# A change to a kernel

A Trainium2 kernel in raw Bass. Each change is traced through the code before it is run; then its result is given, and at the end why.

## The inputs

From the reference program:

~~~python
D_MODEL = 1024
BATCH = 1
SEQ = 256
DEPTH = 2
DEC_BATCH = 8
DEC_SEQ = 8
PAST_LEN = 2048
PAGE_SIZE = 128
GLA_HEADS = 4
GLA_DK = 64
GLA_DV = 128
GLA_LOWRANK = 16
GLA_GATE_NORMALIZER = 16.0
GLA_CHUNK = 16
GDN_HEADS = 4
GDN_DK = 128
GDN_DV = 128
GDN_CHUNK = 64
CONV_W = 4
GDN_CONV_DIM = GDN_HEADS * (2 * GDN_DK + GDN_DV)
MIX_WIDTH = GLA_HEADS * GLA_DV + GDN_HEADS * GDN_DV
D_FF_DENSE = 2816
N_EXPERTS = 8
TOP_K = 2
D_FF_EXPERT = 3584
N_DENSE = (DEPTH + 1) // 2
N_MOE = DEPTH // 2
EPS = 1e-6
_SIZES = (GLA_HEADS * GLA_DK, GLA_HEADS * GLA_DK, GLA_HEADS * GLA_DV, GLA_LOWRANK, GLA_HEADS * GLA_DV,
          GDN_CONV_DIM, GDN_HEADS, GDN_HEADS, GDN_HEADS * GDN_DV)
PROJ_DIM = int(sum(_SIZES))
SPLIT_IDX = tuple(int(s) for s in np.cumsum(_SIZES)[:-1])
kernel_name = 'hymba_gla_gdn_adaln_decoder_step'
~~~

The reference program's inputs, by name, type and shape:

~~~text
x_prompt: float32 [1, 256, 1024]
x_sample: float32 [8, 8, 1024]
c_prompt: float32 [1, 1024]
c_sample: float32 [8, 1024]
state_gla: float32 [2, 8, 4, 64, 128]
state_gdn: float32 [2, 8, 4, 128, 128]
state_conv: float32 [2, 8, 3, 1536]
w_ada: float32 [2, 1024, 6144]
b_ada: float32 [2, 6144]
norm_mix: float32 [2, 1024]
w_in: float32 [2, 1024, 3608]
w_gla_gate: float32 [2, 16, 256]
b_gla_gate: float32 [2, 256]
gla_norm: float32 [2, 128]
w_conv: float32 [2, 4, 1536]
a_log: float32 [2, 4]
dt_bias: float32 [2, 4]
gdn_norm: float32 [2, 128]
w_out: float32 [2, 1024, 1024]
norm_ffn: float32 [2, 1024]
w_ff_gate: float32 [1, 1024, 2816]
w_ff_up: float32 [1, 1024, 2816]
w_ff_down: float32 [1, 2816, 1024]
w_router: float32 [1, 1024, 8]
w_exp_gate: float32 [1, 8, 1024, 3584]
w_exp_up: float32 [1, 8, 1024, 3584]
w_exp_down: float32 [1, 8, 3584, 1024]
w_ada_final: float32 [1024, 2048]
b_ada_final: float32 [2048]
norm_final: float32 [1024]
~~~

## The kernel

This version passes the check below. Parts that the changes do not touch are left out, as marked.

~~~python
from contextlib import ExitStack
import numpy as np
import concourse.bass as bass
from concourse import mybir
ALU = mybir.AluOpType
ACT = mybir.ActivationFunctionType
AX = mybir.AxisListType
F32 = mybir.dt.float32
F32R = mybir.dt.float32r
BF16 = mybir.dt.bfloat16
I32 = mybir.dt.int32
P = 128
D = 1024
KD = D // P
TP, NSEQ, LSEQ = 256, 8, 8
TS = NSEQ * LSEQ
T = TP + TS
DEPTH = 2
NC_ = 1 + NSEQ
GH, GK, GV = 4, 64, 128
NH, NK = 4, 128
CT = 12
CW = 4
LR = 16
GATE_NORM = 16.0
EPS = 1e-6
FD = 2816 // P
NE = 8
FE = 3584
CH = 512
NCH = FE // CH
HALF = KD * CH // 2
SLOTS = 8
PARTS = 5
LEAD = 3
N_ADA = 28
UNITS = 29
AB = 32
N_OUT = 2
SUB = 32
WORK = 14080
BIG = -1.0e30
CAP = P
MAXPASS = -(-T // CAP)
TD = KD * T
FAR = 4096.0
TILES = [(0, P), (P, P), (TP, TS)]
LEVELS = [1, 2, 4, 8, 16, 32, 64]
H_ADA, H_IN, H_OUT, H_GU, H_DN = 8, (UNITS + 1) // 2, 2 * N_OUT, FD, 2 * KD
AT_IN = [H_ADA, H_ADA + H_IN + 3 * H_ADA + H_OUT + H_GU + H_DN]
AT_ADA = [0] + [a + H_IN + H_ADA * i for a in AT_IN for i in range(3)]
AT_OUT = [a + H_IN + 3 * H_ADA for a in AT_IN]
AT_GU = AT_OUT[0] + H_OUT
AT_DN = AT_GU + H_GU
AT_MOE = AT_OUT[1] + H_OUT
GATE, UP, DOWN = range(3)
ORDER = [(GATE, 0), (UP, 0)] + [x for c in range(1, NCH) for x in ((GATE, c), (UP, c), (DOWN, c - 1))] + [(DOWN, NCH - 1)]
PER_E = 2 * len(ORDER)
NG = NE * NCH
def moe_slots():
    for g in range(NG + 1):
        for kind, at in ((GATE, g), (UP, g), (DOWN, g - 1)):
            if 0 <= at < NG:
                yield from ((kind, at, b) for b in range(2))
MOE = list(moe_slots())
SPREAD = [(GATE, 1), (UP, 0), (UP, 1), (DOWN, 0)]
R_SLOTS, R_PARTS = 7, 3
PER_LAYER = {
# ... lines 69 to 79 left out
SM = {}
def _pack(table, names):
    at = 0
    for name, n in names:
        table[name] = (at, n)
        at += n
    return at
N_SM = _pack(SM, [("c", KD * NC_), ("b_ada", 4 * N_ADA), ("nm0", KD), ("nm1", KD), ("nf0", KD), ("nf1", KD), ("nfin", KD)]
             + [(f"{n}{l}", w) for l in range(DEPTH)
                for n, w in (("bg", 2), ("wconv", CT * CW), ("glan", 1), ("gdnn", 1), ("alog", NH), ("dtb", NH))])
CF = {}
N_CF = _pack(CF, [("ident", P), ("ones", P), ("tri", P), ("tri_s", TS), ("strict", P), ("seq", NSEQ), ("block", TS)])
CB = {}
N_CB = _pack(CB, [("level", len(LEVELS) * P), ("neg_u", P), ("neg_us", TS), ("neg_l", P), ("neg_ls", TS),
                  ("iota", P), ("reset", T), ("before", NE * NE)])
def shape_constants():
# ... lines 96 to 99 left out
    def put(dst, table, name, v):
        at, n = table[name]
        dst[:v.shape[0], at:at + n] = v
# ... lines 103 to 117 left out
    put(b, CB, "reset", np.tile(np.where(t < TP, t % P != 0, (t - TP) % LSEQ != 0), (P, 1)))
    e = np.arange(NE)
    put(b, CB, "before", np.tile((e[None, :] < e[:, None]).reshape(-1), (P, 1)))
    return f, b
def mid(ap, n):
    return ap.unsqueeze(1).to_broadcast([ap.shape[0], n, ap.shape[1]])
def last(ap, n):
    return ap.unsqueeze(len(ap.shape)).to_broadcast([*ap.shape, n])
def build(nc, A, O):
    ctx = ExitStack()
    with ctx:
        def sb(name, shape, dt=F32):
            return ctx.enter_context(nc.sbuf_tensor(name, shape, dt))
        def sem(name):
            return ctx.enter_context(nc.semaphore(name))
        B = [ctx.enter_context(nc.psum_tensor(f"bank{i}", [P, 512], F32)) for i in range(8)]
        with ExitStack() as over:
            wlo = over.enter_context(nc.sbuf_tensor("wlo", [P, SLOTS, HALF], F32R))
        raw = sb("raw", [P, SLOTS, HALF])
        whi = sb("whi", [P, PARTS, HALF], F32R)
        xT = sb("xT", [P, KD, T])
# ... lines 139 to 144 left out
        rs = sb("rs", [P, T])
# ... lines 146 to 155 left out
        LG = gAB
# ... lines 157 to 160 left out
        warm = sb("warm", [P, 1])
        flag = sb("flag", [P, 1], I32)
        def overlay(*wanted):
            with ExitStack() as over:
                return [over.enter_context(nc.sbuf_tensor(n, [P, size], dt)) for n, size, dt in wanted]
# ... lines 166 to 171 left out
        _ = sb("region", [P, WORK + 2 * TD])
        hT, hh, hl = (t[:, :].rearrange("p (k t) -> p k t", k=KD) for t in (hT_, hh_, hl_))
        def w(at, n):
            return W[:, at:at + n]
        def v3(ap, a):
            return ap.rearrange("p (a b) -> p a b", a=a)
        def col(name):
            at, n = SM[name]
            return small[:, at:at + n]
        def cst(name, rows=P):
            at, n = CF[name]
            return cf[0:rows, at:at + n]
        def cbf(name, rows=P):
            at, n = CB[name]
            return cb[0:rows, at:at + n]
        ident, ones = cst("ident"), cst("ones")
        TL = 4 * T
        QK, V1, G1, ZT = w(0, TL), w(TL, TL), w(2 * TL, TL), w(3 * TL, TL)
        CV = w(4 * TL, 3 * TL)
        R = 7 * TL
        qk3, v13, g13, zt3, cv3 = v3(QK, 4), v3(V1, 4), v3(G1, 4), v3(ZT, 4), v3(CV, CT)
        LA = v3(w(R, 2 * T), 2)
        R1 = R + 2 * T
        XPW, XSW = TP + CW - 1, LSEQ + CW - 1
        at = R1
        def take(n):
            nonlocal at
            at += n
            assert at <= WORK + TD, at
            return w(at - n, n)
        XP = v3(take(4 * XPW), 4)
        XS = take(4 * NSEQ * XSW).rearrange("p (c s u) -> p c s u", c=4, s=NSEQ)
        OC = take(CT * NC_ * 3).rearrange("p (c s u) -> p c s u", c=CT, s=NC_)
        SC = take(CT * NSEQ * 3).rearrange("p (c s u) -> p c s u", c=CT, s=NSEQ)
        AR = AB + 2 * NH
        LRT = take(T)[0:AB + 2 * NH, :]
        LAE = take(2 * T)
        at = R1
        NJ = [P - SUB * j for j in range(P // SUB)]
        def gla_set():
            gea = take(2 * sum(NJ))
            return [gea, [v3(gea[:, 2 * sum(NJ[:j]):2 * sum(NJ[:j + 1])], 2) for j in range(len(NJ))]]\
                + [v3(take(256), 2) for _ in range(3)]
        GSET = [gla_set()]
        GVT = take(512)
        GKDT = take(256)
        GAT = take(512)
        GS = v3(take(256), 2)
        GVM = v3(take(1024), NSEQ)
        GSS = [v3(w(TL, 1024), NSEQ), v3(take(1024), NSEQ)]
# ... lines 222 to 224 left out
        DS = w(R, NH * NSEQ * NK).rearrange("p (h s v) -> p h s v", h=NH, s=NSEQ)
        at = R + NH * NSEQ * NK
        DSP = v3(take(NH * NK), NH)
        DSET = [[w(512 * i, 512) for i in range(7)] + [take(512), take(512)],
                [w(R + 512 * i, 512) for i in range(8)] + [take(512)]]
        DM, DMB, DT, DY = DSET[0][3], DSET[0][4], DSET[0][5], DSET[0][7]
        D01, D34 = w(0, 1024), w(3 * 512, 1024)
        WQ_AT = (WORK, WORK + NSEQ * P)
        SBANK = ((B[3], B[4]), (B[1], B[2]))
        STATE_AT = (0, 1, 3, 4)
        YBANK, TBANK = ((B[0], B[1]), (B[5], B[6]), (B[0], B[5])), ((B[2], B[4]), (B[3], B[7]), (B[2], B[4]))
        ABANK = B[1]
        RBANK = (B[2], B[3], B[4], B[7])
        SQ = v3(w(4 * TL, TD), KD)
        FAH, FAL = v3(fah_[:, :], FD), v3(fal_[:, :], FD)
        FSG = [rs[:, :], rv[:, :]]
        AROW = w(WORK + TD - CH, CH)
        CBF = w(KD * P, N_CB)
        HTH, HTL, ONEH = (v3(t[:, :], 3) for t in (hth_, htl_, oneh_))
        HGH, HGL = (t[:, :].rearrange("p (e k t) -> p e k t", e=2, k=KD) for t in (hgh_, hgl_))
        EATH, EATL = v3(eath_[:, :], 2), v3(eatl_[:, :], 2)
        at = 2 * 3 * D + 3 * P + 4 * D + 4 * CH
        ONEW = v3(take(3 * P), 3)
        ONEWT = take(T)
        EA = v3(take(2 * CH), 2)
        YE = take(D)
        XE = take(D)
        CMP, CEQ = (w(at - D + 3 * NE * NE * i, 3 * NE * NE).rearrange("p (a b) -> p a b", b=NE) for i in range(2))
        assert at <= WORK + TD
        GAB, GOB = (B[4], B[7]), (B[5], B[0])
        sems = {}
        def S(name):
            if name not in sems:
                sems[name] = sem(name)
            return sems[name]
        def after(eng, name, l, v):
            eng.wait_ge(S(name), PER_LAYER[name] * l + v)
        landed = [S(f"landed{s}") for s in range(SLOTS)]
        def group_of(n):
            for x, at in enumerate(AT_ADA):
                if at <= n < at + H_ADA:
                    return x
        SPLITS = [n for n in range(AT_MOE + len(MOE)) if group_of(n) is None]
        NTH = {n: i for i, n in enumerate(SPLITS)}
        def part(n):
            return NTH[n] % PARTS
        KINDS = [S("e_gate_mm"), S("e_up_mm"), S("e_down_mm")]
# ... lines 272 to 286 left out
        def split_high(ac, n):
            ac.wait_ge(landed[n % SLOTS], 16 * (n // SLOTS + 1))
            if NTH[n] >= PARTS:
                ac.wait_ge(*used(SPLITS[NTH[n] - PARTS]))
            ac.activation(whi[:, part(n), 0:width(n)], raw[:, n % SLOTS, 0:width(n)], ACT.Copy).then_inc(S("w_high"), 1)
        def split_low(ve, n):
            ve.wait_ge(S("w_high"), NTH[n] + 1)
            ve.tensor_tensor(wlo[:, n % SLOTS, 0:width(n)], raw[:, n % SLOTS, 0:width(n)], whi[:, part(n), 0:width(n)],
                             ALU.subtract).then_inc(S("w_low"), 1)
        def width(n):
            return FD * P // 2 if AT_DN <= n < AT_DN + H_DN else HALF
        def parts(n):
            return whi[:, part(n), 0:width(n)], wlo[:, n % SLOTS, 0:width(n)]
        def split_in(pe, n):
            pe.wait_ge(S("w_low"), NTH[n] + 1)
        def levels_of(i):
            return range(7 if i < 2 else 3)
        def at_level(i, v, hs):
            return (4 * v + 2 * i if i < 2 else 28 + 2 * v) + hs + 1
        def at_update(i, v, hs):
            return (4 * (v - 1) + 2 * i if i < 2 else 24 + 2 * (v - 1)) + hs + 1
        class Split:
            def __init__(self, eng, one):
                self.eng, self.one, self.next = eng, one, 0
            def to(self, n):
                while self.next < len(SPLITS) and SPLITS[self.next] <= n:
                    self.one(self.eng, SPLITS[self.next])
                    self.next += 1
        N_FAST = AT_MOE + len(MOE)
        N_SPLIT = len(SPLITS)
        def again(x, j):
            return S("e_gate_mm"), x * PER_E + (2 * NG + j + 1)
        def again_landed(x, j):
            before = len(range(j % R_SLOTS, N_FAST, SLOTS))
            return landed[j % R_SLOTS], x * (16 * PER_E // R_SLOTS) + 16 * (before + j // R_SLOTS + 1)
        def again_high(ac, x, j):
            ac.wait_ge(*again_landed(x, j))
            ac.wait_ge(*again(x, j - R_PARTS))
            ac.activation(whi[:, j % R_PARTS, :], raw[:, j % R_SLOTS, :], ACT.Copy).then_inc(S("w_high"), 1)
        def again_low(ve, x, j):
            ve.wait_ge(S("w_high"), x * PER_E + (N_SPLIT + j + 1))
            ve.tensor_tensor(wlo[:, j % R_SLOTS, :], raw[:, j % R_SLOTS, :], whi[:, j % R_PARTS, :], ALU.subtract)\
              .then_inc(S("w_low"), 1)
        def moe_row(e, kind, c, b):
            return e * PER_E + (2 * ORDER.index((kind, c)) + b)
        class Own:
            def __init__(self, eng, name):
                self.eng, self.name, self.n = eng, name, {}
            def go(self, ins, name=None):
                name = name or self.name
                self.n[name] = self.n.get(name, 0) + 1
                ins.then_inc(S(name), 1)
            def do(self, ins, name=None):
                self.go(ins, name)
                self.eng.wait_ge(S(name or self.name), self.n[name or self.name])
        block = ctx.enter_context(nc.Block())
        def md(base, n=KD):
            return mod[:, base:base + n, :]
        @block.sync
        def _(sp):
            sp.dma_start(small[:, :], A["small"]).then_inc(S("const_in"), 16)
            sp.dma_start(cf[:, :], A["cf"]).then_inc(S("const_in"), 16)
            def load(n, src):
                if n >= SLOTS:
                    sp.wait_ge(*used(n - SLOTS))
                sp.dma_start(raw[:, n % SLOTS, 0:width(n)], src).then_inc(landed[n % SLOTS], 16)
            def load_ada(x, b):
                for g in range(4):
                    load(AT_ADA[x] + 4 * b + g, A["ada"][2 * (4 * x + g) + b, :, :])
            load_ada(0, 0)
            sp.dma_start(xT[:], A["xT"]).then_inc(S("x_in"), 16)
            load_ada(0, 1)
            sp.dma_start(CBF, A["cb"]).then_inc(S("late_in"), 16)
# ... lines 360 to 389 left out
            def store(dst, src, name):
                po.dma_start(dst, src).then_inc(S(name), 16)
                waits.append(name)
# ... lines 393 to 422 left out
        def _(pe):
            def mm(out, lhsT, rhs, start=True, stop=True, **k):
                return pe.matmul(out, lhsT, rhs, start=start, stop=stop, **k)
            def sum_squares(t, sq, j):
                pe.wait_ge(S("sq_norm"), KD * (t - 1) + (j + 1))
                ins = mm(B[0][:, 0:T], ones, sq[:, j, :], j == 0, j == KD - 1)
                if j == KD - 1:
                    ins.then_inc(S("ss_norm"), 1)
            def finish_heads(tag, sq, meanwhile):
                pe.wait_ge(S(f"sq_{tag[0]}"), tag[1])
                q = v3(sq, 4)
                for h in range(4):
                    ins = mm(B[0][32 * h:32 * h + 32, 0:T], ones[:, 0:32], q[:, h, :])
                ins.then_inc(S(f"ss_{tag[0]}"), 1)
                meanwhile()
                pe.wait_ge(S(f"rs_{tag[0]}"), tag[1])
                for h in range(4):
                    ins = mm(RBANK[h][:, 0:T], ident[:, 32 * h:32 * h + 1].to_broadcast([P, P]), rs[:, :])
                ins.then_inc(S(f"rsb_{tag[0]}"), 1)
            def mm3(out, w_high, w_low, x_high, x_low, first, last):
                mm(out, w_high, x_high, first, False)
                mm(out, w_low, x_high, False, False)
                return mm(out, w_high, x_low, False, last)
# ... lines 446 to 460 left out
            def ada_turn(x):
                pe.wait_ge(S("ada_rows"), x + 1)
                for j in range(4):
                    ins = pe.transpose(ABANK[:, j * P:(j + 1) * P], AROW[:, j * P:(j + 1) * P], ident)
                ins.then_inc(S("ada_turned"), 1)
            ada(0, 0, 1, 2, 3)
            for l in range(DEPTH):
# ... lines 468 to 505 left out
                for i, (t0, nt) in enumerate(TILES):
                    _, GE, GKT, GKE, GQD = GSET[i % 2]
# ... lines 508 to 602 left out
                def invert(group):
# ... lines 604 to 606 left out
                    for v in levels_of(group[0]):
                        for i in group:
                            nt = TILES[i][1]
                            DMB, DT, DU, DY = DSET[i % 2][4:8]
# ... lines 611 to 619 left out
                        for i in group if v else ():
                            nt = TILES[i][1]
                            DMB, DT, DU, DY = DSET[i % 2][4:8]
# ... lines 623 to 687 left out
                def sample_state(h):
                    after(pe, "dvm", l, h + 1)
                    if h >= 2:
                        after(pe, "gdn_sstate", l, h - 1)
                    vm = (D01, D34)[h % 2]
                    for c in range(2):
                        ins = mm(SBANK[h % 2][c][:, :], DSET[0][2][0:TS, h * P:(h + 1) * P], vm[0:TS, 512 * c:512 * c + 512])
                    ins.then_inc(S("dss_mm"), 1)
# ... lines 696 to 714 left out
                if l == 0:
                    for u in range(FD):
# ... lines 717 to 721 left out
                        for b in range(2):
                            c = slice(b * P, (b + 1) * P)
                            for k in range(KD):
                                if (u, b) == (0, 0):
                                    pe.wait_ge(S("hl_ff"), k + 1)
                                ins = mm3(B[2 * b + u % 2][:, 0:T], wh[:, k, c], wl[:, k, c], hh[:, k, :], hl[:, k, :],
                                          k == 0, k == KD - 1)
                        ins.then_inc(S("gu_mm"), 1)
                    pe.wait_ge(S("ff_act"), FD)
                    for j in range(KD):
# ... lines 732 to 741 left out
                            ins.then_inc(S("down_mm"), 1)
                        if j >= 2:
                            sum_squares(3, hT, j - 2)
                    for j in (KD - 2, KD - 1):
                        sum_squares(3, hT, j)
            for k in range(KD):
                pe.wait_ge(S("h_norm"), KD * (2 * DEPTH - 1) + (k + 1))
                if k == 0:
                    pe.wait_ge(S("hs_norm"), 2 * DEPTH)
                for i, (t0, nt) in enumerate(TILES):
                    ins = mm(B[0][0:nt, NE * i:NE * (i + 1)], hT[:, k, t0:t0 + nt], wrt[:, k, :], k == 0 and i == 0, k == KD - 1,
                             skip_group_check=True)
            ins.then_inc(S("logits_mm"), 1)
            for i, (t0, nt) in enumerate(TILES):
                for c in range(2):
# ... lines 757 to 759 left out
                    for k in range(4):
                        ins = pe.transpose(B[2 + u % 2][0:nt, k * P:(k + 1) * P], hT[:, 4 * c + k, t0:t0 + nt], ident)
                    ins.then_inc(S("htok_tr"), 1)
            pe.wait_ge(S("sel"), 1)
# ... lines 764 to 774 left out
            def gather(e, c, bank):
                for i, (t0, nt) in enumerate(TILES):
                    f = slice(512 * c, 512 * c + 512)
                    mm(bank[:, :], ONEH[0:nt, i, :], HTH[0:nt, i, f], i == 0, False)
                    ins = mm(bank[:, :], ONEH[0:nt, i, :], HTL[0:nt, i, f], False, i == 2)
                return ins
            def turn_gathered(c, bank):
                for k in range(4):
                    f = 4 * c + k
                    ins = pe.transpose(bank[:, k * P:(k + 1) * P], XE[:, f * P:(f + 1) * P], ident)
                return ins
            def turn_weights(bank):
                for i, (t0, nt) in enumerate(TILES):
                    ins = pe.transpose(bank[:, t0:t0 + nt], ONEW[0:nt, i, :], ident[0:nt, 0:nt])
                return ins
            def turn_act(c, bank):
                for a in range(4):
                    ins = pe.transpose(bank[:, a * P:(a + 1) * P], EA[:, c, a * P:(a + 1) * P], ident)
                return ins
            def scatter(j, bank):
                return mm(bank[:, 0:T], YE[:, j * P:(j + 1) * P], ONEWT)
            def widen(o, x, wh, wl, b):
                for a in range(4):
                    k = 4 * b + a
                    mm(o, HGH[:, x, k, :], wh[:, a, :], k == 0, False)
                    mm(o, HGH[:, x, k, :], wl[:, a, :], False, False)
                    ins = mm(o, HGL[:, x, k, :], wh[:, a, :], False, k == KD - 1)
                return ins
            def narrow(c, x, wh, wl, b):
                for a in range(2):
                    f = slice((2 * b + a) * P, (2 * b + a + 1) * P)
                    xh, xl = EATH[:, x, f], EATL[:, x, f]
                    for q in range(2):
                        o, m = B[6 + q][:, :], slice(512 * q, 512 * q + 512)
                        mm(o, xh, wh[:, a, m], c == 0 and b == 0 and a == 0, False)
                        mm(o, xh, wl[:, a, m], False, False)
                        ins = mm(o, xl, wh[:, a, m], False, c == NCH - 1 and b == 1 and a == 1)
                return ins
# ... lines 813 to 919 left out
        def _(ac):
            own = Own(ac, "act_own")
            def act(out, in_, func, **k):
                return ac.activation(out, in_, func, **k)
            def rsqrt_seed(tag, x=None, y=None):
                x = rv[:, :] if x is None else x
                y = rs[:, :] if y is None else y
                act(warm[:, :], warm[:, :], ACT.Ln, bias=1.0)
                ac.wait_ge(S(f"var_{tag[0]}"), tag[1])
                own.do(act(y, x, ACT.Ln))
                act(y, y, ACT.Exp, scale=-0.5).then_inc(S(f"rs0_{tag[0]}"), 1)
            ac.wait_ge(S("const_in"), 32)
            own.do(act(warm[:, :], small[:, 0:1], ACT.Square))
            act(col("c"), col("c"), ACT.Silu).then_inc(S("cs"), 1)
            high = Split(ac, split_high)
            def ada_rows(x):
                ac.wait_ge(S("ada_mm"), 2 * x + 2)
                act(AROW, ABANK[:, :], ACT.Copy).then_inc(S("ada_rows"), 1)
            def squares(sq, j, ready, v):
                ac.wait_ge(S(ready), v)
                act(sq[:, j, :], xT[:, j, :], ACT.Square).then_inc(S("sq_norm"), 1)
            def norm(t, shift, parts):
                rsqrt_seed(("norm", t))
                if t == 1:
                    ada_rows(0)
                    high.to(AT_IN[0])
                ac.wait_ge(S("hs_norm"), t)
                if parts:
                    act(hh[:, :, TP:], hT[:, :, TP:], ACT.Copy)
                for k in range(KD):
                    ac.wait_ge(S("hx_norm"), KD * (t - 1) + (k + 1))
                    b = md(shift)[:, k, 0:1]
                    if parts:
                        act(hh[:, k, 0:TP], hT[:, k, 0:TP], ACT.Identity, bias=b).then_inc(S("hh"), 1)
                    act(hT[:, k, 0:TP], hT[:, k, 0:TP], ACT.Identity, bias=b).then_inc(S("h_norm"), 1)
            for j in range(KD):
                squares(hT, j, "x_in", 16)
            for l in range(DEPTH):
                if l:
                    high.to(AT_IN[l] + 2)
                norm(2 * l + 1, 48 * l, True)
                high.to(AT_IN[l] + 2)
                x = 3 * l + 1
                dest = [None] * CT + [qk3[:, j, :] for j in range(4)] + [v13[:, j, :] for j in range(4)]\
                    + [g13[:, j, :] for j in range(4)] + [zt3[:, j, :] for j in range(4)]
                wc = v3(col(f"wconv{l}"), CT)
                after(ac, "proj_mm", l, 1)
                act(LRT, B[0][0:AR, 0:T], ACT.Copy).then_inc(S("proj"), 1)
                def exponentials(i):
                    (t0, nt), (GEA, GE, GKT, GKE, GQD) = TILES[i], GSET[i % 2]
                    la = LA[:, :, t0:t0 + nt]
                    after(ac, "gla_arg", l, i + 1)
                    if i < 2:
                        act(GEA, GEA, ACT.Exp)
                        act(GKT[:, :, 0:nt], GKT[:, :, 0:nt], ACT.Exp)
                    else:
                        act(GKT[:, :, 0:nt], la, ACT.Exp, scale=-1.0)
                    act(GKE[:, :, 0:nt], GKE[:, :, 0:nt], ACT.Exp)
                    act(GQD[:, :, 0:nt], la, ACT.Exp).then_inc(S("gla_exp"), 1)
                for u in range(UNITS - 1):
                    bank = B[(u + 1) % 2]
                    after(ac, "proj_mm", l, u + 2)
                    if u < CT:
# ... lines 983 to 987 left out
                        act(XP[:, u % 4, CW - 1:], bank[:, 0:TP], ACT.Copy)
                        act(XS[:, u % 4, :, CW - 1:], v3(bank[:, TP:T], NSEQ), ACT.Copy).then_inc(S("proj"), 1)
                    else:
                        act(dest[u], bank[:, 0:T], ACT.Silu if u >= 20 else ACT.Copy).then_inc(S("proj"), 1)
# ... lines 992 to 996 left out
                    if u == 3:
# ... lines 998 to 1001 left out
                        act(gEA[:, :], col(f"alog{l}"), ACT.Exp)
                        act(v3(gEB[:, :], 3), v3(gAB[:, :], 3)[:, :, NH:2 * NH], ACT.Exp, scale=-1.0).then_inc(S("gact"), 1)
                    if u == 7:
                        after(ac, "zb", l, 1)
                        own.do(act(LAE, w(R, 2 * T), ACT.Abs))
                        own.do(act(LAE, LAE, ACT.Exp, scale=-1.0))
                        act(LAE, LAE, ACT.Ln, bias=1.0).then_inc(S("zl"), 1)
                    if u == 11:
                        after(ac, "gamc", l, 1)
                        act(gEG[:, :], gGC[:, :], ACT.Exp)
                        act(gDK[:, :], gD[:, :], ACT.Exp).then_inc(S("gexp"), 1)
                    if u == 17:
                        exponentials(0)
                for i, (t0, nt) in enumerate(TILES):
# ... lines 1016 to 1022 left out
                    if i < 2:
                        act(hT[:, 0:GH:2, t0:t0 + nt], v3(GOB[0][:, 0:2 * nt], 2), ACT.Copy)
                        act(hT[:, 1:GH:2, t0:t0 + nt], v3(GOB[1][:, 0:2 * nt], 2), ACT.Copy).then_inc(S("gla_o"), 1)
                    else:
                        act(hT[:, 0:GH, t0:t0 + nt], v3(B[5][:, 0:GH * nt], 4), ACT.Copy).then_inc(S("gla_o"), 1)
                ada_rows(x)
                rsqrt_seed(("heads", 2 * l + 1))
                after(ac, "gla_out", l, 48)
                after(ac, "gla_fin", l, 1)
                def prepare(i):
# ... lines 1033 to 1041 left out
                    own.go(act(DX[0:nt, 0:n4], DX[0:nt, 0:n4], ACT.Exp))
                    act(DY[0:nt, 0:n4], DY[0:nt, 0:n4], ACT.Exp).then_inc(S("dmask"), 1)
                    for b, bank in enumerate((B[0], B[4])):
                        after(ac, "dtb", l, 2 * i + b + 1)
# ... lines 1046 to 1048 left out
                    after(ac, "dat", l, i + 1)
                    act(DX[:, 0:n4], B[3][:, 0:n4], ACT.Exp).then_inc(S("drowe"), 1)
                def invert(group):
                    for v in levels_of(group[0])[1:]:
                        for i in group:
                            nt, DY = TILES[i][1], DSET[i % 2][7]
                            for hs in range(2):
                                after(ac, "dy_mm", l, at_level(i, v, hs))
                                act(DY[0:nt, 2 * hs * nt:(2 * hs + 2) * nt], YBANK[i][hs][0:nt, 0:2 * nt],
                                    ACT.Copy).then_inc(S("dy"), 1)
                def finish(i):
                    (t0, nt), (DVB, DKB, DKD, DM, DMB, DT, DU, DY, DX) = TILES[i], DSET[i % 2]
                    n4 = 4 * nt
                    after(ac, "dw_mm", l, i + 1)
                    act(DMB[:, 0:n4], B[5][:, 0:n4], ACT.Copy, scale=-1.0).then_inc(S("dw"), 1)
                    if i == 2:
                        high.to(AT_OUT[l] + 1)
                    after(ac, "dvn_mm", l, i + 1)
                    act(DY, B[6][:, :], ACT.Copy).then_inc(S("dvn"), 1)
                    after(ac, "do_mm", l, i + 1)
                    act(hT[:, GH:, t0:t0 + nt], v3(B[7][:, 0:n4], 4), ACT.Copy).then_inc(S("do"), 1)
                for first in (0, 2):
                    group = (0, 1) if first == 0 else (2,)
# ... lines 1072 to 1076 left out
                for k in range(GH):
                    act(hh[:, k, :], hT[:, k, :], ACT.Copy).then_inc(S("hh"), 1)
                ada_rows(x + 2)
                rsqrt_seed(("heads", 2 * l + 2))
                for h in range(NH):
                    after(ac, "gdn_fin", l, h + 1)
                    act(hh[:, GH + h, :], hT[:, GH + h, :], ACT.Copy).then_inc(S("hh"), 1)
                for j in range(KD):
                    if j % 2:
# ... lines 1086 to 1099 left out
            ac.wait_ge(S("lg_shift"), 1)
            act(lgE[:, :], lgE[:, :], ACT.Exp).then_inc(S("lg_exp"), 1)
            for u in range(6):
                i, c = u // 2, u % 2
# ... lines 1104 to 1106 left out
            def tokens(c, bank):
                return act(XE[:, 512 * c:512 * c + 512], bank[:, :], ACT.Copy)
            def gathered_high(x, c, bank):
                return act(HGH[:, x, 4 * c:4 * c + 4, :], v3(bank[:, :], 4), ACT.Copy)
            def result():
                act(YE[:, 0:512], B[6][:, :], ACT.Copy)
                return act(YE[:, 512:], B[7][:, :], ACT.Copy)
# ... lines 1114 to 1119 left out
            def beside(e, c, kind, b):
                if e < NE - 1 and c in (3, 4) and (kind, b) in ((UP, 0), (DOWN, 0)):
                    v = 2 * e + 3 + kind // 2
                    if c == 3:
                        ac.wait_ge(S("e_gather_mm"), v)
                        tokens(kind // 2, B[5]).then_inc(S("e_tok"), 1)
                    else:
                        ac.wait_ge(S("e_xt_mm"), v)
                        gathered_high((e + 1) % 2, kind // 2, B[5]).then_inc(S("hg_high"), 1)
                if c == 5 and (kind, b) == (UP, 0):
                    ac.wait_ge(S("e_wT_mm"), e + 1)
                    act(ONEWT, B[5][:, 0:T], ACT.Copy).then_inc(S("e_wT"), 1)
# ... lines 1132 to 1176 left out
            for j in range(KD):
                squares(SQ, j, "x_moe", j + 1)
            norm(5, 96, False)
        @block.vector
        def _(ve):
            own = Own(ve, "vec_own")
            do, go = own.do, own.go
            tt, ts, stt, cp = ve.tensor_tensor, ve.tensor_scalar, ve.scalar_tensor_tensor, ve.tensor_copy
            def refine(tag, y, v, t):
                ve.wait_ge(S(f"rs0_{tag[0]}"), tag[1])
                do(tt(t, y, y, ALU.mult))
                do(stt(t, t, -0.5, v, ALU.mult, ALU.mult))
                do(stt(y, t, 1.5, y, ALU.add, ALU.mult))
            def norm(t, shift, scale, ahead=None):
                ve.wait_ge(S("ss_norm"), t)
                do(ts(rv[:, :], B[0][:, 0:T], 1.0 / D, EPS, ALU.mult, ALU.add), "var_norm")
                refine(("norm", t), rs[:, :], rv[:, :], rt[:, :])
                if t == 1:
                    ada_add(0)
                A_, B_ = md(scale), md(shift)
                hs, xs = (v[:, :, TP:].rearrange("p k (s u) -> p k s u", s=NSEQ) for v in (hT, xT))
                do(tt(hT[:, :, TP:], xT[:, :, TP:], mid(rs[:, TP:], KD), ALU.mult))
                do(tt(hs, hs, last(A_[:, :, 1:], LSEQ), ALU.mult))
                go(tt(hs, hs, last(B_[:, :, 1:], LSEQ), ALU.add), "hs_norm")
                for k in range(KD):
                    go(stt(hT[:, k, 0:TP], xT[:, k, 0:TP], A_[:, k, 0:1], rs[:, 0:TP], ALU.mult, ALU.mult), "hx_norm")
                if ahead is not None:
                    low.to(ahead)
            def low_parts(phase, name, tiles=range(KD)):
                for k in tiles:
                    ve.wait_ge(S("hh"), KD * phase + (k + 1))
                    go(tt(hl[:, k, :], hT[:, k, :], hh[:, k, :], ALU.subtract), name)
            def finish_heads(tag, h0, gate, weight, done, sq, each, x, meanwhile=None):
                o = hT[:, h0:h0 + 4, :]
                do(tt(v3(sq, 4), o, o, ALU.mult), f"sq_{tag[0]}")
                if meanwhile:
                    meanwhile()
                ve.wait_ge(S(f"ss_{tag[0]}"), tag[1])
                do(ts(rv[:, :], B[0][:, 0:T], 1.0 / GV, EPS, ALU.mult, ALU.add), f"var_{tag[0]}")
                ada_add(x)
                refine(tag, rs[:, :], rv[:, :], rt[:, :])
                go(cp(rt[:, 0:1], rs[:, 0:1]), f"rs_{tag[0]}")
                do(stt(o, v3(gate, 4), weight, o, ALU.mult, ALU.mult))
                ve.wait_ge(S(f"rsb_{tag[0]}"), tag[1])
                for h in range(4):
                    go(tt(o[:, h, :], o[:, h, :], RBANK[h][:, 0:T], ALU.mult), done if each or h == 3 else None)
            def residual(bank, j, gt, name):
                do(stt(xT[:, j, 0:TP], bank[:, 0:TP], md(gt)[:, j, 0:1], xT[:, j, 0:TP], ALU.mult, ALU.add))
                xs = v3(xT[:, j, TP:], NSEQ)
                do(tt(v3(rt[:, 0:TS], NSEQ), v3(bank[:, TP:T], NSEQ), last(md(gt)[:, j, 1:], LSEQ), ALU.mult))
                do(tt(xs, xs, v3(rt[:, 0:TS], NSEQ), ALU.add), name)
            ve.memset(gAB[:, :], 0.0)
            ve.memset(gGC[:, :], 0.0)
# ... lines 1230 to 1232 left out
            bada = col("b_ada")
            low = Split(ve, split_low)
            def ada_add(x):
                ve.wait_ge(S("ada_turned"), x + 1)
                turned = ABANK[:, :].rearrange("p (j g n) -> p j g n", j=4, g=4)[:, :, :, 0:NC_]
                do(tt(mod[:, 16 * x:16 * x + 16, :].rearrange("p (g j) n -> p j g n", g=4), turned,
                      last(bada[:, 16 * x:16 * x + 16].rearrange("p (g j) -> p j g", g=4), NC_), ALU.add), "ada_done")
                for name, at in (("nm0", 8), ("nf0", 32), ("nm1", 56), ("nf1", 80), ("nfin", 104)):
                    if 16 * x <= at < 16 * x + 16:
                        do(stt(md(at), md(at), 1.0, last(col(name), NC_), ALU.add, ALU.mult))
            ve.wait_ge(S("x_in"), 16)
            for l in range(DEPTH):
                m0 = 48 * l
                norm(2 * l + 1, m0, m0 + 8, AT_IN[l] + 2 if l else AT_IN[l])
                for k in range(KD):
                    ve.wait_ge(S("h_norm"), KD * 2 * l + (k + 1))
                    low_parts(3 * l, "hl_in", (k,))
                if l == 0:
                    low.to(AT_IN[l] + 2)
                    ve.wait_ge(S("late_in"), 32)
                    do(cp(cb[:, :], CBF))
                x = 3 * l + 1
                do(ve.memset(XP[:, :, 0:CW - 1], 0.0), "xp_ready")
                after(ve, "conv_in", l, 16)
                wc = v3(col(f"wconv{l}"), CT)
                for c in range(CT):
                    s = c % 4
                    after(ve, "proj", l, c + 2)
                    do(cp(XS[:, s, :, 0:CW - 1], SC[:, c, :, :]))
                    xs, ys, yp = XS[:, s, :, :], v3(cv3[:, c, TP:], NSEQ), cv3[:, c, 0:TP]
                    for j in range(CW - 1):
                        go(stt(yp, XP[:, s, j:j + TP], wc[:, c, j:j + 1], yp, ALU.mult, ALU.add))
                        do(stt(ys, xs[:, :, j:j + LSEQ], wc[:, c, j:j + 1], ys, ALU.mult, ALU.add))
                    go(cp(OC[:, c, 0, :], XP[:, s, TP:TP + 3]))
                    do(cp(OC[:, c, 1:, :], xs[:, :, LSEQ:LSEQ + 3]), "cv_raw")
# ... lines 1268 to 1285 left out
                    if c == 8:
# ... lines 1287 to 1290 left out
                        for p in range(2):
                            go(ve.tensor_tensor_scan(LAE[:, p * T:(p + 1) * T], cbf("reset"), LA[:, p, :], 0.0, ALU.mult, ALU.add))
                        ve.wait_ge(S("vec_own"), own.n["vec_own"])
                        do(cp(la, LAE), "la")
                    if c == 9:
# ... lines 1296 to 1322 left out
                def operands(i):
# ... lines 1324 to 1330 left out
                    else:
                        go(cp(v3(gEB_[:, :], 2), GQD[:, :, LSEQ - 1:TS:LSEQ]))
                    ve.wait_ge(S("vec_own"), own.n["vec_own"])
                    go(tt(GKT[:, :, 0:nt], GKT[:, :, 0:nt], k, ALU.mult))
                    go(tt(GKE[:, :, 0:nt], GKE[:, :, 0:nt], k, ALU.mult))
# ... lines 1336 to 1398 left out
                def masked(i, v, hs):
                    nt, (DM, DMB) = TILES[i][1], DSET[i % 2][3:5]
                    if v:
                        after(ve, "dy_mm", l, at_level(i, v - 1, hs))
                    c = slice(2 * hs * nt, (2 * hs + 2) * nt)
                    lev = v3(cbf("level", nt), 7)
                    do(tt(v3(DMB[0:nt, c], 2), v3(DM[0:nt, c], 2), mid(lev[:, v, 0:nt], 2), ALU.mult), "dmb")
# ... lines 1406 to 1500 left out
                def sample_values(h):
                    vm = v3((D01, D34)[h % 2], NSEQ)
                    go(tt(vm[0:TS, :, :], mid(DY[0:TS, h * P:(h + 1) * P], NSEQ), last(cst("seq", TS), NK), ALU.mult), "dvm")
                    do(tt(DS[:, h, :, :], DS[:, h, :, :], last(v3(gEL[:, :], 4)[:, h, :], NK), ALU.mult))
                def sample_state(h):
                    after(ve, "dss_mm", l, h + 1)
                    for c in range(2):
                        d = DS[:, h, 4 * c:4 * c + 4, :]
                        go(tt(d, d, v3(SBANK[h % 2][c][:, :], 4), ALU.add), "gdn_sstate" if c else None)
                finish_heads(("heads", 2 * l + 2), 4, ZT, col(f"gdnn{l}"), "gdn_fin", w(4 * TL, TL), True, x + 2,
                             lambda: low_parts(3 * l + 1, "hl_out", range(GH)))
                low_parts(3 * l + 1, "hl_out", range(GH, KD))
                sample_values(0)
                sample_values(1)
                go(cp(rt[:, 0:1], rs[:, 0:1]), "gdn_done")
                for j in range(KD):
                    after(ve, "out_mm", l, j + 1)
                    residual(B[5 + j % 2], j, m0 + 16, "x_mix")
                    if j % 2:
                        low.to(AT_OUT[l] + j // 2 + 2)
                    if j - 1 in STATE_AT:
                        h = STATE_AT.index(j - 1)
                        sample_state(h)
                        if h < 2:
                            sample_values(h + 2)
                norm(2 * l + 2, m0 + 24, m0 + 32, AT_OUT[l] + H_OUT + 2)
                if l == 0:
                    for k in range(KD):
                        ve.wait_ge(S("h_norm"), KD + (k + 1))
                        low_parts(2, "hl_ff", (k,))
                    after(ve, "gdn_state_out", 0, 32)
                    for u in range(FD):
                        e = FSG[u % 2]
                        ve.wait_ge(S("ff_silu"), u + 1)
                        do(tt(e, e, B[2 + u % 2][:, 0:T], ALU.mult))
                        do(cp(FAH[:, u, :], e))
                        do(tt(FAL[:, u, :], e, FAH[:, u, :], ALU.subtract), "ff_act")
                        low.to(AT_GU + u + LEAD)
                    for j in range(KD):
                        ve.wait_ge(S("down_mm"), 2 * j + 2)
                        residual(B[4 + j % 2], j, m0 + 40, "x_ff")
                        if j < KD - 1:
                            low.to(AT_DN + 2 * j + 1 + LEAD)
            ve.wait_ge(S("logits_mm"), 1)
            after(ve, "gdn_state_out", DEPTH - 1, 32)
            go(ve.memset(LG[:, :], 0.0))
            ve.wait_ge(S("vec_own"), own.n["vec_own"])
            go(cp(LG[:, 0:16], B[0][:, 0:16]))
            do(cp(LG[0:TS, 16:24], B[0][0:TS, 16:24]))
# ... lines 1550 to 1568 left out
            for u in range(6):
                i, c = u // 2, u % 2
                nt, f = TILES[i][1], slice(512 * c, 512 * c + 512)
                ve.wait_ge(S("htok_high"), u + 1)
                tt(HTL[0:nt, i, f], B[2 + c][0:nt, :], HTH[0:nt, i, f], ALU.subtract).then_inc(S("htok"), 1)
            ve.wait_ge(S("pos_mm"), 1)
            do(ve.memset(pos[:, :], FAR))
# ... lines 1576 to 1587 left out
            def onehot(col):
                for i, (t0, nt) in enumerate(TILES):
                    ins = ts(ONEH[0:nt, i, :], cbf("iota", nt), pos3[0:nt, i, col], None, ALU.is_equal)
                return ins
            def onehot_weights(col):
                for i, (t0, nt) in enumerate(TILES):
                    ins = ts(ONEW[0:nt, i, :], cbf("iota", nt), pos3[0:nt, i, col], cwp3[0:nt, i, col],
                             ALU.is_equal, ALU.mult)
                return ins
            def gathered_low(x, c, bank):
                h = slice(4 * c, 4 * c + 4)
                return tt(HGL[:, x, h, :], v3(bank[:, :], 4), HGH[:, x, h, :], ALU.subtract)
            def turned_low(x):
                return tt(EATL[:, x, :], B[4][:, :], EATH[:, x, :], ALU.subtract)
            def gated(x, bank):
                return tt(EA[:, x, :], EA[:, x, :], bank[:, :], ALU.mult)
            def scattered(j, bank):
                return tt(hT[:, j, :], hT[:, j, :], bank[:, 0:T], ALU.add)
# ... lines 1606 to 1646 left out
            with ve.If(more > 0):
                ve.wait_ge(S("e_gather_mm"), 2 * NE)
                ve.wait_ge(S("e_wT_mm"), NE)
                with ve.Fori(1, MAXPASS) as r:
                    ts(pos[:, :], pos[:, :], -float(CAP), None, ALU.add).then_inc(S("shifted"), 1)
                    with ve.Fori(0, NE) as e:
                        x = (r - 1) * NE + e
# ... lines 1654 to 1670 left out
                            ve.wait_ge(S("e_sc_mm"), x * KD + (KD * NE + j + 1))
                            scattered(j, B[4]).then_inc(S("e_scatter"), 1)
                ve.wait_ge(S("e_scatter"), MAXPASS * NE * KD)
            for j in range(KD):
                residual(hT[:, j, :], j, 48 + 40, "x_moe")
            norm(5, 96, 104)
            ve.wait_ge(S("h_norm"), KD * 5)
            ve.wait_ge(S("vec_own"), own.n["vec_own"])
            go(cp(rt[:, 0:1], rs[:, 0:1]), "y_done")
def tiles(a):
    *lead, r, c = a.shape
    return np.moveaxis(a.reshape(*lead, r // P, P, c), -2, -3)
def halves(a, width=CH, rows=KD // 2):
    r, c = a.shape
    t = a.reshape(r // P // rows, rows, P, c // width, width).transpose(3, 0, 2, 1, 4)
    return np.ascontiguousarray(t).reshape(-1, P, rows * width)
def columns(v):
    return np.moveaxis(v.reshape(*v.shape[:-1], -1, P), -1, 0)
def lay_out(x):
    f = np.float32
    out = {}
    xs = np.concatenate([x["x_prompt"].reshape(TP, D), x["x_sample"].reshape(TS, D)], 0)
    out["xT"] = tiles(xs.T)
    q, k, v, lr, g, qkv, a, b, z = np.split(x["w_in"], np.cumsum([256, 256, 512, 16, 512, 1536, 4, 4]), axis=-1)
# ... lines 1695 to 1713 left out
    def put(name, val):
        at, n = SM[name]
        sm[:, at:at + n] = val.reshape(P, n)
# ... lines 1717 to 1735 left out
OUTS = {"y": (P, KD, T), "conv": (DEPTH, P, CT, NC_, 3), "gla_p": (DEPTH, P, 2, GV), "gla_s": (DEPTH, 2, P, NSEQ, GV),
        "gdn_p": (DEPTH, P, NH, NK), "gdn_s": (DEPTH, P, NH, NSEQ, NK)}
def kernel(**inputs):
# ... lines 1739 to 1742 left out
    A = {k: nc.dram_tensor(f"in_{k}", v.shape, mybir.dt.from_np(v.dtype), kind="ExternalInput").ap()
         for k, v in arrays.items()}
    O = {k: nc.dram_tensor(f"out_{k}", s, F32, kind="ExternalOutput").ap() for k, s in OUTS.items()}
# ... lines 1746 to 1757 left out
~~~

## The check

Each version is built for the chip and then run in the instruction-level simulator with its race detector on. The run must end, and the outputs must be finite and agree with the reference within bounds. A version can fail by a data race, a semaphore race, a deadlock, NaN or inf, wrong values, a read of memory that it has not written, or a refusal by the build. The simulator fills memory that was never written with NaN and refuses most reads of bytes that still belong to an earlier tile.

## Change 1, to the kernel above

~~~diff
--- before.py
+++ after.py
@@ -745,7 +745,7 @@
                     for j in (KD - 2, KD - 1):
                         sum_squares(3, hT, j)
             for k in range(KD):
-                pe.wait_ge(S("h_norm"), KD * (2 * DEPTH - 1) + (k + 1))
+                pe.wait_ge(S("h_norm"), k + 1)
                 if k == 0:
                     pe.wait_ge(S("hs_norm"), 2 * DEPTH)
                 for i, (t0, nt) in enumerate(TILES):
@@ -924,10 +924,9 @@
             def rsqrt_seed(tag, x=None, y=None):
                 x = rv[:, :] if x is None else x
                 y = rs[:, :] if y is None else y
-                act(warm[:, :], warm[:, :], ACT.Ln, bias=1.0)
+                act(warm[:, :], warm[:, :], ACT.Abs_reciprocal_sqrt, bias=1.0)
                 ac.wait_ge(S(f"var_{tag[0]}"), tag[1])
-                own.do(act(y, x, ACT.Ln))
-                act(y, y, ACT.Exp, scale=-0.5).then_inc(S(f"rs0_{tag[0]}"), 1)
+                act(y, x, ACT.Abs_reciprocal_sqrt).then_inc(S(f"rs0_{tag[0]}"), 1)
             ac.wait_ge(S("const_in"), 32)
             own.do(act(warm[:, :], small[:, 0:1], ACT.Square))
             act(col("c"), col("c"), ACT.Silu).then_inc(S("cs"), 1)
@@ -945,13 +944,14 @@
                     high.to(AT_IN[0])
                 ac.wait_ge(S("hs_norm"), t)
                 if parts:
-                    act(hh[:, :, TP:], hT[:, :, TP:], ACT.Copy)
+                    act(hh[:, :, TP:], hT[:, :, TP:], ACT.Copy).then_inc(S("hh_sample"), 1)
                 for k in range(KD):
                     ac.wait_ge(S("hx_norm"), KD * (t - 1) + (k + 1))
                     b = md(shift)[:, k, 0:1]
                     if parts:
                         act(hh[:, k, 0:TP], hT[:, k, 0:TP], ACT.Identity, bias=b).then_inc(S("hh"), 1)
-                    act(hT[:, k, 0:TP], hT[:, k, 0:TP], ACT.Identity, bias=b).then_inc(S("h_norm"), 1)
+                    else:
+                        act(hT[:, k, 0:TP], hT[:, k, 0:TP], ACT.Identity, bias=b).then_inc(S("h_norm"), 1)
             for j in range(KD):
                 squares(hT, j, "x_in", 16)
             for l in range(DEPTH):
@@ -1187,21 +1187,35 @@
                 do(tt(t, y, y, ALU.mult))
                 do(stt(t, t, -0.5, v, ALU.mult, ALU.mult))
                 do(stt(y, t, 1.5, y, ALU.add, ALU.mult))
-            def norm(t, shift, scale, ahead=None):
+            def norm(t, shift, scale, ahead=None, phase=None, name=None):
+                A_, B_ = md(scale), md(shift)
+                hs, xs = (v[:, :, TP:].rearrange("p k (s u) -> p k s u", s=NSEQ) for v in (hT, xT))
+                if t > 1:
+                    do(tt(hs, xs, last(A_[:, :, 1:], LSEQ), ALU.mult))
+                if ahead is not None:
+                    low.to(ahead)
                 ve.wait_ge(S("ss_norm"), t)
                 do(ts(rv[:, :], B[0][:, 0:T], 1.0 / D, EPS, ALU.mult, ALU.add), "var_norm")
                 refine(("norm", t), rs[:, :], rv[:, :], rt[:, :])
                 if t == 1:
+                    do(tt(hT[:, :, TP:], xT[:, :, TP:], mid(rs[:, TP:], KD), ALU.mult))
                     ada_add(0)
-                A_, B_ = md(scale), md(shift)
-                hs, xs = (v[:, :, TP:].rearrange("p k (s u) -> p k s u", s=NSEQ) for v in (hT, xT))
-                do(tt(hT[:, :, TP:], xT[:, :, TP:], mid(rs[:, TP:], KD), ALU.mult))
-                do(tt(hs, hs, last(A_[:, :, 1:], LSEQ), ALU.mult))
+                    do(tt(hs, hs, last(A_[:, :, 1:], LSEQ), ALU.mult))
+                else:
+                    do(tt(hT[:, :, TP:], hT[:, :, TP:], mid(rs[:, TP:], KD), ALU.mult))
                 go(tt(hs, hs, last(B_[:, :, 1:], LSEQ), ALU.add), "hs_norm")
-                for k in range(KD):
-                    go(stt(hT[:, k, 0:TP], xT[:, k, 0:TP], A_[:, k, 0:1], rs[:, 0:TP], ALU.mult, ALU.mult), "hx_norm")
-                if ahead is not None:
-                    low.to(ahead)
+                for k in range(KD + 1):
+                    if k < KD:
+                        go(stt(hT[:, k, 0:TP], xT[:, k, 0:TP], A_[:, k, 0:1], rs[:, 0:TP], ALU.mult, ALU.mult), "hx_norm")
+                    if name is None:
+                        continue
+                    if k == 1:
+                        ve.wait_ge(S("hh_sample"), t)
+                        go(tt(hl[:, :, TP:], hT[:, :, TP:], hh[:, :, TP:], ALU.subtract))
+                    if k:
+                        ve.wait_ge(S("hh"), KD * phase + k)
+                        go(stt(hl[:, k - 1, 0:TP], hT[:, k - 1, 0:TP], B_[:, k - 1, 0:1], hh[:, k - 1, 0:TP],
+                               ALU.add, ALU.subtract), name)
             def low_parts(phase, name, tiles=range(KD)):
                 for k in tiles:
                     ve.wait_ge(S("hh"), KD * phase + (k + 1))
@@ -1213,10 +1227,10 @@
                     meanwhile()
                 ve.wait_ge(S(f"ss_{tag[0]}"), tag[1])
                 do(ts(rv[:, :], B[0][:, 0:T], 1.0 / GV, EPS, ALU.mult, ALU.add), f"var_{tag[0]}")
-                ada_add(x)
                 refine(tag, rs[:, :], rv[:, :], rt[:, :])
                 go(cp(rt[:, 0:1], rs[:, 0:1]), f"rs_{tag[0]}")
                 do(stt(o, v3(gate, 4), weight, o, ALU.mult, ALU.mult))
+                ada_add(x)
                 ve.wait_ge(S(f"rsb_{tag[0]}"), tag[1])
                 for h in range(4):
                     go(tt(o[:, h, :], o[:, h, :], RBANK[h][:, 0:T], ALU.mult), done if each or h == 3 else None)
@@ -1243,10 +1257,7 @@
             ve.wait_ge(S("x_in"), 16)
             for l in range(DEPTH):
                 m0 = 48 * l
-                norm(2 * l + 1, m0, m0 + 8, AT_IN[l] + 2 if l else AT_IN[l])
-                for k in range(KD):
-                    ve.wait_ge(S("h_norm"), KD * 2 * l + (k + 1))
-                    low_parts(3 * l, "hl_in", (k,))
+                norm(2 * l + 1, m0, m0 + 8, AT_IN[l] + 2 if l else None, 3 * l, "hl_in")
                 if l == 0:
                     low.to(AT_IN[l] + 2)
                     ve.wait_ge(S("late_in"), 32)
@@ -1523,11 +1534,8 @@
                         sample_state(h)
                         if h < 2:
                             sample_values(h + 2)
-                norm(2 * l + 2, m0 + 24, m0 + 32, AT_OUT[l] + H_OUT + 2)
+                norm(2 * l + 2, m0 + 24, m0 + 32, AT_OUT[l] + H_OUT + 2, 2, "hl_ff" if l == 0 else None)
                 if l == 0:
-                    for k in range(KD):
-                        ve.wait_ge(S("h_norm"), KD + (k + 1))
-                        low_parts(2, "hl_ff", (k,))
                     after(ve, "gdn_state_out", 0, 32)
                     for u in range(FD):
                         e = FSG[u % 2]
@@ -1674,7 +1682,7 @@
             for j in range(KD):
                 residual(hT[:, j, :], j, 48 + 40, "x_moe")
             norm(5, 96, 104)
-            ve.wait_ge(S("h_norm"), KD * 5)
+            ve.wait_ge(S("h_norm"), KD * 2)
             ve.wait_ge(S("vec_own"), own.n["vec_own"])
             go(cp(rt[:, 0:1], rs[:, 0:1]), "y_done")
 def tiles(a):
~~~

### Trace

1. The diff, hunk by hunk.
- PE router loop: the `h_norm` wait drops from `KD * (2 * DEPTH - 1) + (k + 1)` to `k + 1`.
- `rsqrt_seed`: Ln then Exp becomes one `Abs_reciprocal_sqrt`; touches `warm`, `rs`, `rv`.
- ACT `norm`: new `hh_sample` increment; the in-place shift of `hT[:, k, 0:TP]` and its `h_norm` increment run only when `parts` is false.
- DVE `norm`: new scale write into `hT[:, :, TP:]` and `low.to(ahead)`, both before the `ss_norm` wait; the `hl` split is folded into the loop.
- `finish_heads`: `ada_add(x)` moves later.
- Two `norm` call sites lose their `h_norm`/`low_parts` loops; the final wait becomes `KD * 2`.

2. `h_norm` counts. In the printed ACT code `norm(2 * l + 1, 48 * l, True)` now adds nothing for t = 1 and 3, and `norm(5, 96, False)` adds 8. The call for t = 2 and 4 is in left-out lines. The router needs only hT at t = 4, and hl at t = 2 is fed through `hh`, so consistency asks for parts true at t = 2 and false at t = 4. Then t = 4 gives 1..8, matching `k + 1`, and t = 5 ends at 16, matching `KD * 2`.

3. `hh_sample` and `hh`. With parts calls at t = 1, 2, 3 the sample count is 1, 2, 3, equal to the wait `hh_sample >= t`. For `hh`, each phase is 8: layer 0 input gives 1..8, heads give 9..16, feed-forward gives 17..24, layer 1 input gives 25..32. The new wait `KD * phase + k` with phase 0, 2, 3 and k = 1..8 lands on 1..8, 17..24, 25..32. These agree.

4. Arithmetic of the folded split. ACT writes hh = hT + b. DVE writes hl = (hT + B_) - hh by `stt(..., ALU.add, ALU.subtract)`, which is what the old shift and subtraction gave. At k = 0 only hT[:, 0] is issued; at k = 1 the sample part and part 0; at k = 8 only part 7. ACT and DVE both only read hT there. Does anything printed still need the shifted hT prompt columns in parts norms? The projections and feed-forward use hh and hl, so none is seen.

5. `rsqrt_seed`. Wait on `var_*`, one activation from `rv` to `rs`, increment `rs0_*`. The dropped intermediate wait protected only the Ln-to-Exp pair, which is gone. `refine` still does one Newton step. The Trainium skill names Rsqrt and Reciprocal as inaccurate; it does not say how this function behaves, so no fault is drawn from it.

6. `finish_heads`. `ada_add(x)` reads ABANK = B[1]. RBANK is B[2], B[3], B[4], B[7], so the PE broadcast that may now run beside it uses other banks. `ada_turned >= x + 1` does not depend on `rs_heads` in the printed `ada_turn`. Its `mod` writes use `do`, so later DVE readers are behind them.

7. DVE `norm`, early `low.to(ahead)`. For t = 3, `ahead` is AT_IN[1] + 2, and ACT runs `high.to(AT_IN[l] + 2)` before `norm(3, ...)`, so the w_high it needs does not depend on `var_norm`. For t = 2 and 4 the matching `high.to` stands in left-out lines; undecided.

8. DVE `norm`, early write. The new line is `do(tt(hs, xs, last(A_[:, :, 1:], LSEQ), ALU.mult))` under `if t > 1`, ahead of `ve.wait_ge(S("ss_norm"), t)`. `hs` is hT[:, 0..7, 256:320]. Formerly every write of hT in `norm` stood after that wait. Who uses hT while `ss_norm` is pending?
- t = 1: branch not taken; squares go to hT but the write follows the wait.
- t = 5: squares go to `SQ`, that is w(4 * TL, TD). The earlier readers of hT, `residual(hT[:, j, :], ...)`, run on DVE itself with `do`. Closed.
- t = 2 and 4: the squares' buffer is in left-out lines; undecided.
- t = 3: PE runs `sum_squares(3, hT, j - 2)` inside the down loop and `sum_squares(3, hT, j)` for j = 6, 7. The square buffer is hT itself.

9. The t = 3 case by hand. `sum_squares` reads `sq[:, j, :]`, all 320 columns, after `sq_norm >= 8 * 2 + j + 1`, and increments `ss_norm` to 3 only at j = 7. The squares come from ACT's `act(sq[:, j, :], xT[:, j, :], ACT.Square)`; the call site for t = 3 is left out, but PE's read fixes the buffer as hT.
   On DVE the last trip is `residual(B[5], 7, m0 + 40, "x_ff")`, with no `low.to` since j = KD - 1. Then l = 1 starts with `norm(3, 48, 56, ...)`, whose first instruction writes hT[:, 0..7, 256:320].
   Square 7 needs xT[:, 7, :] finished, which is the final `x_ff` increment, made by the instruction just before this write. So square 7 on ACT, and PE's read of it, run beside the DVE write.

10. Is there a line that orders them? The DVE instructions between `x_ff` and the write hold only their own wait on `x_ff`, a DVE increment. No wait on `sq_norm` or `ss_norm` stands before it; `ss_norm >= 3` comes after. DVE's earlier `down_mm >= 16` waits cover PE matmuls before `sum_squares(3, hT, 6)` and `(3, hT, 7)`, which PE issues after the down loop. So the PE reads of hT[:, 6..7, 256:320] and the DVE write of those bytes have no order in either direction. Nor has ACT's square write of tile 7 against the DVE write.

11. Consequence. If ACT's square lands after DVE, hs later holds x squared times rs rather than x times A times rs; if DVE lands first into PE's view, the sum of squares for the sample columns is wrong. Values may go wrong on some schedules, while the unordered pair is present on every one.

12. Weighing. Semaphore totals, the folded split and the moved `ada_add` hold on printed lines. The early scale write at t = 3 lands in the live square buffer with nothing ordering it, and the race detector should report that before any output is compared. The left-out `high.to` for t = 2 leaves a small chance of a hang met earlier. The forecast is a data race on hT sample columns.

Verdict before the run: it fails with a data race (chance of passing: 4 in 100).

### Result

The version failed with a data race.

~~~text
RaceCondition: Single-core race (core 0)
WRITE(hT) without proper synchronization with prior op READ(hT) which is PE instruction #3127, but this WRITE is only synchronized with PE instructions through #3126.
Prior Instruction I-4985 :  PE Matmult wait:S[sq_norm]>=22 out=[dt.float32@bank0_set:[[512, 128], [1, 320]]] in=[dt.float32@hT_set+1600:[[2560, 128], [1, 320]], dt.float32@cf_set+128:[[648, 128], [1, 128]]] start_tensor_calc=False stop_tensor_calc=False tile_size=(128, 128) tile_position=(0, 0) 
Current Instruction I-16987 : DVE TensorTensor wait:S[x_ff]>=8 out=[dt.float32@hT_set+256:[[2560, 128], [320, 8], [1, 64]]] in=[dt.float32@xT_set+256:[[2560, 128], [320, 8], [1, 64]], dt.float32@mod_set+505:[[1008, 128], [9, 8], [1, 8], [0, 8]]] op=AluOpType.mult  update:S[vec_own]++1
~~~

## Trying a fix

Steps 9 and 10 found it. I-4985 waits `sq_norm` >= 22, so it is `sum_squares(3, hT, 5)`, PE #3127. I-16987, waiting `x_ff` >= 8, is the early `hs` write, ordered only through #3126. At t = 3 that write must follow `ss_norm` >= 3.

~~~diff
--- before.py
+++ after.py
@@ -1191,5 +1191,5 @@
                 A_, B_ = md(scale), md(shift)
                 hs, xs = (v[:, :, TP:].rearrange("p k (s u) -> p k s u", s=NSEQ) for v in (hT, xT))
-                if t > 1:
+                if t > 1 and t != 3:
                     do(tt(hs, xs, last(A_[:, :, 1:], LSEQ), ALU.mult))
                 if ahead is not None:
@@ -1197,4 +1197,6 @@
                 ve.wait_ge(S("ss_norm"), t)
                 do(ts(rv[:, :], B[0][:, 0:T], 1.0 / D, EPS, ALU.mult, ALU.add), "var_norm")
+                if t == 3:
+                    do(tt(hs, xs, last(A_[:, :, 1:], LSEQ), ALU.mult))
                 refine(("norm", t), rs[:, :], rv[:, :], rt[:, :])
                 if t == 1:
~~~

At t = 3 the `hs` write now follows `ss_norm` >= 3, hence every square and every PE read of them, and still precedes the multiply by `rs`. No semaphore total changes, and `low.to` stays early. At t = 5 the squares use `SQ`. The run got past t = 2, and t = 4 likely shares its code. The remaining risk is a later fault in layer 1, or a left-out `h_norm` wait. Chance of passing: 85 in 100.

The patched version passed the check.

The pass confirms that moving the t = 3 product below `ss_norm` >= 3 cures the race. It gives up the early product there; `low.to(ahead)` stays early, and t = 2, 4 and 5 keep their early product. The forecast's "t = 4 likely shares its code" was a guess at left-out lines, which the pass bears out only as far as that no race appears at t = 4. The patched version was not run on a chip.

## Why change 1 failed

The rule is in the code: `ss_norm` is what closes PE's reads of the square buffer. In the original kernel every hT write in `norm` came after the `ss_norm` wait. A wait on `down_mm` reaches PE only up to the matmul that carries the counted increment, and DVE's own wait on `x_ff`, a DVE count, adds nothing about PE.

A chip would be exposed too: by the Trainium skill's architecture page, engines run in parallel and only semaphores order them. No run printed here shows wrong values.

The trace in hindsight. Steps 8 to 10 decided it. Step 10 is false in one range: "the PE reads of hT[:, 6..7, 256:320]" should be tiles 5..7. `sum_squares(3, hT, 5)` is issued in trip j = 7 after the last `down_mm` increment, so `down_mm` >= 16 does not cover it.

The second pair in step 10, ACT's square of tile 7 against the same DVE write, was not reported; the patched version lacks it, since the hT write at t = 3 follows `ss_norm`.

Step 2 (the t = 2 and t = 4 calls), step 7 and step 8 (the squares at t = 2 and 4) rested on left-out lines. The patched version keeps the counts, the early `low.to(ahead)` and the early hT write at t = 2 and 4, so its pass settles those doubts in the simulator.

To carry over. When a write is hoisted above a semaphore wait, list who still reads or writes the destination until that wait, including instructions that another engine issues after its last increment that the hoisted write is ordered behind.
